# Reordering of the mixer's conv, pooling and pointwise stages across PE, ACT and DVE, with the PSUM group plan to match

A Trainium2 kernel in raw Bass, reviewed for correctness before it was run.

## The reference

~~~python
import jax
import jax.numpy as jnp
from jax import lax
import numpy as np
D_MODEL = 1024
BATCH = 1
SEQ = 256
DEPTH = 2
DEC_BATCH = 8
DEC_SEQ = 8
PAST_LEN = 2048
PAGE_SIZE = 128
N_META = 16
MIX_WIDTH = D_MODEL
POOL_WIDTH = MIX_WIDTH // 2
CONV_WIDTH = MIX_WIDTH - POOL_WIDTH
POOL_WINDOWS = (2, 4, 8, 16)
N_POOL_GROUPS = len(POOL_WINDOWS)
POOL_GROUP = POOL_WIDTH // N_POOL_GROUPS
POOL_BUF = max(POOL_WINDOWS) - 1
CONV_KERNEL = 31
CONV_BUF = CONV_KERNEL - 1
IN_COLS = POOL_WIDTH + 2 * CONV_WIDTH
D_FF = ((8 * D_MODEL // 3 + 255) // 256) * 256
N_EXPERTS = 8
TOP_K = 2
EXPERT_FF = 7 * D_MODEL // 2
N_DENSE = (DEPTH + 1) // 2
N_MOE = DEPTH // 2
RMS_EPS = 1e-6
LN_EPS = 1e-5
kernel_name = 'hybrid_pool_conformer_conv_decoder_step'
def _rmsnorm(x, g):
    xf = x.astype(jnp.float32)
    y = xf * lax.rsqrt(jnp.mean(xf * xf, axis=-1, keepdims=True) + RMS_EPS)
    return (y * g.astype(jnp.float32)).astype(x.dtype)
def _layernorm(x, g, b):
    xf = x.astype(jnp.float32)
    mu = jnp.mean(xf, axis=-1, keepdims=True)
    var = jnp.mean(jnp.square(xf - mu), axis=-1, keepdims=True)
    y = (xf - mu) * lax.rsqrt(var + LN_EPS)
    return (y * g.astype(jnp.float32) + b.astype(jnp.float32)).astype(x.dtype)
def _pool_mixer(u_past, u_new, start_pos, w_grp, scale):
    n_past = u_past.shape[1]
    ext = jnp.concatenate([u_past.astype(u_new.dtype), u_new], axis=1)
    length = ext.shape[1]
    cs = jnp.cumsum(ext.astype(jnp.float32), axis=1)
    cs0 = jnp.pad(cs, ((0, 0), (1, 0), (0, 0)))
    rows = jnp.arange(n_past, length)
    pos = start_pos + rows
    pooled = []
    for g, win in enumerate(POOL_WINDOWS):
        ch = slice(g * POOL_GROUP, (g + 1) * POOL_GROUP)
        lo = jnp.maximum(rows + 1 - win, 0)
        s = cs0[:, rows + 1, ch] - cs0[:, lo, ch]
        cnt = jnp.minimum(pos + 1, win).astype(jnp.float32)
        pooled.append(s / cnt[None, :, None])
    pooled = jnp.concatenate(pooled, axis=-1) - u_new.astype(jnp.float32)
    b, t, _ = u_new.shape
    pg = pooled.astype(u_new.dtype).reshape(b, t, N_POOL_GROUPS, POOL_GROUP)
    out = jnp.einsum('btgc,gcd->btgd', pg, w_grp).reshape(b, t, POOL_WIDTH) * scale
    return out, ext[:, length - POOL_BUF:]
def _conv_module(a_past, z, dw_w, dw_b, ln_g, ln_b, pw_w):
    v = z[..., :CONV_WIDTH] * jax.nn.sigmoid(z[..., CONV_WIDTH:])
    ext = jnp.concatenate([a_past.astype(v.dtype), v], axis=1)
    y = lax.conv_general_dilated(
        ext, dw_w[:, None, :].astype(v.dtype), window_strides=(1,), padding='VALID',
        dimension_numbers=('NWC', 'WIO', 'NWC'), feature_group_count=CONV_WIDTH) + dw_b
    y = jax.nn.silu(_layernorm(y, ln_g, ln_b))
    return y @ pw_w, ext[:, ext.shape[1] - CONV_BUF:]
def _swiglu(x, wg, wu, wd):
    return (jax.nn.silu(x @ wg) * (x @ wu)) @ wd
def _moe(x, router_w, wg, wu, wd):
    b, t, d = x.shape
    xf = x.reshape(b * t, d)
    logits = (xf @ router_w).astype(jnp.float32)
    top_val, top_idx = lax.top_k(logits, TOP_K)
    gates = jax.nn.softmax(top_val, axis=-1)
    combine = jnp.sum(jax.nn.one_hot(top_idx, N_EXPERTS, dtype=jnp.float32) * gates[..., None], axis=1)
    y = jnp.zeros((b * t, d), jnp.float32)
    for e in range(N_EXPERTS):
        y = y + combine[:, e:e + 1] * _swiglu(xf, wg[e], wu[e], wd[e]).astype(jnp.float32)
    return y.astype(x.dtype).reshape(b, t, d)
def _trunk(h, pool_pasts, conv_pasts, pool_start, norm1_g, w_in, pool_w, pool_scale, conv_dw_w, conv_dw_b,
           conv_ln_g, conv_ln_b, conv_pw_w, w_out, norm2_g, ffn_w_gate, ffn_w_up, ffn_w_down,
           router_w, moe_w_gate, moe_w_up, moe_w_down):
    new_pool, new_conv = [], []
    for l in range(DEPTH):
        hn = _rmsnorm(h, norm1_g[l])
        u = hn @ w_in[l]
        pool_out, pool_buf = _pool_mixer(pool_pasts[l], u[..., :POOL_WIDTH], pool_start, pool_w[l], pool_scale[l])
        conv_out, conv_buf = _conv_module(conv_pasts[l], u[..., POOL_WIDTH:], conv_dw_w[l], conv_dw_b[l],
                                          conv_ln_g[l], conv_ln_b[l], conv_pw_w[l])
        h = h + jnp.concatenate([pool_out, conv_out], axis=-1) @ w_out[l]
        hn = _rmsnorm(h, norm2_g[l])
        if l % 2 == 0:
            i = l // 2
            h = h + _swiglu(hn, ffn_w_gate[i], ffn_w_up[i], ffn_w_down[i])
        else:
            i = l // 2
            h = h + _moe(hn, router_w[i], moe_w_gate[i], moe_w_up[i], moe_w_down[i])
        new_pool.append(pool_buf)
        new_conv.append(conv_buf)
    return h, jnp.stack(new_pool), jnp.stack(new_conv)
def setup_inputs(seed: int = 0) -> dict:
    key = jax.random.key(seed)
    ks = jax.random.split(key, 24)
    f32 = jnp.float32
    def nrm(k, shape, scale):
        return jax.random.normal(k, shape, f32) * scale
    return {
        'x_prompt': nrm(ks[0], (BATCH, SEQ, D_MODEL), 1.0),
        'x_sample': nrm(ks[1], (DEC_BATCH, DEC_SEQ, D_MODEL), 1.0),
        'state_pool': nrm(ks[2], (DEPTH, DEC_BATCH, POOL_BUF, POOL_WIDTH), 1.0),
        'state_conv': nrm(ks[3], (DEPTH, DEC_BATCH, CONV_BUF, CONV_WIDTH), 0.5),
        'meta_tokens': nrm(ks[4], (N_META, D_MODEL), 1.0),
        'norm1_g': 1.0 + nrm(ks[5], (DEPTH, D_MODEL), 0.02),
        'w_in': nrm(ks[6], (DEPTH, D_MODEL, IN_COLS), D_MODEL ** -0.5),
        'pool_w': nrm(ks[7], (DEPTH, N_POOL_GROUPS, POOL_GROUP, POOL_GROUP), POOL_GROUP ** -0.5),
        'pool_scale': 1.0 + nrm(ks[8], (DEPTH, POOL_WIDTH), 0.02),
        'conv_dw_w': nrm(ks[9], (DEPTH, CONV_KERNEL, CONV_WIDTH), CONV_KERNEL ** -0.5),
        'conv_dw_b': nrm(ks[10], (DEPTH, CONV_WIDTH), 0.02),
        'conv_ln_g': 1.0 + nrm(ks[11], (DEPTH, CONV_WIDTH), 0.02),
        'conv_ln_b': nrm(ks[12], (DEPTH, CONV_WIDTH), 0.02),
        'conv_pw_w': nrm(ks[13], (DEPTH, CONV_WIDTH, CONV_WIDTH), CONV_WIDTH ** -0.5),
        'w_out': nrm(ks[14], (DEPTH, MIX_WIDTH, D_MODEL), MIX_WIDTH ** -0.5),
        'norm2_g': 1.0 + nrm(ks[15], (DEPTH, D_MODEL), 0.02),
        'ffn_w_gate': nrm(ks[16], (N_DENSE, D_MODEL, D_FF), D_MODEL ** -0.5),
        'ffn_w_up': nrm(ks[17], (N_DENSE, D_MODEL, D_FF), D_MODEL ** -0.5),
        'ffn_w_down': nrm(ks[18], (N_DENSE, D_FF, D_MODEL), D_FF ** -0.5),
        'router_w': nrm(ks[19], (N_MOE, D_MODEL, N_EXPERTS), D_MODEL ** -0.5),
        'moe_w_gate': nrm(ks[20], (N_MOE, N_EXPERTS, D_MODEL, EXPERT_FF), D_MODEL ** -0.5),
        'moe_w_up': nrm(ks[21], (N_MOE, N_EXPERTS, D_MODEL, EXPERT_FF), D_MODEL ** -0.5),
        'moe_w_down': nrm(ks[22], (N_MOE, N_EXPERTS, EXPERT_FF, D_MODEL), EXPERT_FF ** -0.5),
        'final_norm_g': 1.0 + nrm(ks[23], (D_MODEL,), 0.02),
    }
def reference(x_prompt, x_sample, state_pool, state_conv, meta_tokens, norm1_g, w_in, pool_w, pool_scale,
              conv_dw_w, conv_dw_b, conv_ln_g, conv_ln_b, conv_pw_w, w_out, norm2_g, ffn_w_gate, ffn_w_up,
              ffn_w_down, router_w, moe_w_gate, moe_w_up, moe_w_down, final_norm_g):
    weights = (norm1_g, w_in, pool_w, pool_scale, conv_dw_w, conv_dw_b, conv_ln_g, conv_ln_b, conv_pw_w,
               w_out, norm2_g, ffn_w_gate, ffn_w_up, ffn_w_down, router_w, moe_w_gate, moe_w_up, moe_w_down)
    b = x_prompt.shape[0]
    meta = jnp.broadcast_to(meta_tokens[None].astype(x_prompt.dtype), (b, N_META, D_MODEL))
    hp = jnp.concatenate([meta, x_prompt], axis=1)
    zp = jnp.zeros((DEPTH, b, 0, POOL_WIDTH), x_prompt.dtype)
    zc = jnp.zeros((DEPTH, b, CONV_BUF, CONV_WIDTH), x_prompt.dtype)
    hp, new_pool_p, new_conv_p = _trunk(hp, zp, zc, 0, *weights)
    y_prompt = _rmsnorm(hp[:, N_META:], final_norm_g)
    hs, new_pool_s, new_conv_s = _trunk(x_sample, state_pool, state_conv, PAST_LEN - POOL_BUF, *weights)
    y_sample = _rmsnorm(hs, final_norm_g)
    return (y_prompt, y_sample, new_pool_p, new_conv_p, new_pool_s, new_conv_s)
_drawn_inputs = setup_inputs
def setup_inputs(seed=0):
    import zlib
    import numpy as np
    out = dict(_drawn_inputs(seed))
    spreads = {}
    factors = {}
    for name, (base, spread) in spreads.items():
        noise = np.random.default_rng([zlib.crc32(name.encode()), seed]).standard_normal(out[name].shape)
        drawn = base * np.exp(spread * noise) if base else spread * noise
        out[name] = jnp.asarray(drawn.astype(out[name].dtype))
    for name, factor in factors.items():
        out[name] = (out[name] * factor).astype(out[name].dtype)
    return out
~~~

## The kernel before

This version passed the check below.

Parts that the change does not touch are left out, as marked.

~~~python
import math
from contextlib import ExitStack
import concourse.bass as bass
from concourse import mybir
F32 = mybir.dt.float32
F32R = mybir.dt.float32r
I32 = mybir.dt.int32
U32 = mybir.dt.uint32
ALU = mybir.AluOpType
ACT = mybir.ActivationFunctionType
AX = mybir.AxisListType
ds = bass.ds
P = 128
MM_BANKS = 6
RAW = 6
SPLIT = 3
SLOT = 2048
RSQRT_SEED = float(0x5F1FFFF9)
def hybrid_trunk(nc, x_prompt, x_sample, state_pool, state_conv, meta_tokens, norm1_g, w_in, pool_w,
                 pool_scale, conv_dw_w, conv_dw_b, conv_ln_g, conv_ln_b, conv_pw_w, w_out, norm2_g,
                 ffn_w_gate, ffn_w_up, ffn_w_down, router_w, moe_w_gate, moe_w_up, moe_w_down,
                 final_norm_g, y_prompt, y_sample, pool_p, conv_p, pool_s, conv_s):
    D = x_prompt.shape[2]
    SEQ, META = x_prompt.shape[1], meta_tokens.shape[0]
    DB, DS = x_sample.shape[0], x_sample.shape[1]
    L = w_in.shape[0]
    PW = state_pool.shape[3]
    CW = state_conv.shape[3]
    PB, CB = state_pool.shape[2], state_conv.shape[2]
    TAPS = conv_dw_w.shape[1]
    FF = ffn_w_gate.shape[2]
    NE = router_w.shape[2]
    EF = moe_w_gate.shape[3]
    KD = D // P
    TP = META + SEQ
    T = TP + DB * DS
    TT = T // 3
    KC = CW // P
    NG = PW // P
    NFT = FF // P
    WINDOWS = [2 << g for g in range(NG)]
    assert (L, KD, KC, NG, T % 3) == (2, 8, 4, 4, 0) and TT <= P
    PSEG, CSEG = PB + TP, CB + TP
    PS1, CS1 = PB + DS, CB + DS
    PEXT, CEXT = PSEG + DB * PS1, CSEG + DB * CS1
    HB = DB // 2
    WIN_ORDER = [2, 4, 3, 5, 1, 0]
    POOL_ORDER = (2, 3, 0, 1)
    BLK = 32
    NB = P // BLK
    STEPS = 8
    XW = CSEG + 2
    XN = TP + NB * (STEPS - 1)
    TAPW = NB * STEPS
    ZERO = P - BLK
    VAR_AT = ((0, 1, 2), (1, 1, 5))
    WARM = (12, 10)
    W_AT, D_AT = (0, 1, 2, 4, 6, 9), (3, 5, 7, 8)
    S_POOL_W, S_PW, S_OUT = 10, 11, 12
    MIX_SLOTS = 16
    DOWN_PARTS = [[6, 6, 5, 5], [6, 6, 5, 5], [8, 8, 6], [8, 8, 6]]
    FFN_BASE = MIX_SLOTS
    N_GU = 2 * (FF // 256)
    DOWN_BASE = FFN_BASE + N_GU
    MIX_BASE = [0, DOWN_BASE + sum(len(x) for x in DOWN_PARTS)]
    MOE_BASE = MIX_BASE[1] + MIX_SLOTS
    NJ = EF // 512
    ES = 6 * NJ
    assert ES % RAW == 0
    CHUNKS = NE + 6
    def gate_slot(j):
        return 0 if j == 0 else 6 * j - 2
    def up_slot(j):
        return gate_slot(j) + 2
    def down_slot(j):
        return 6 * j + 8 if j < NJ - 1 else 6 * j + 4
    def turn_slot(j):
        return gate_slot(1) if j == 0 else down_slot(j - 1)
    HALF_DONE = (5, KD - 1)
    GROUP = {}
    def plan(*names):
        for name in names:
            GROUP[name] = len(GROUP)
    plan(*[("x", k) for k in range(KD // 2)], ("params",), *[("x", k) for k in range(KD // 2, KD)])
    for l in range(L):
        plan(*[("win", l, 2 * s + i) for s in WIN_ORDER[:2] for i in (0, 1)])
        plan(("past_pool", l), ("past_conv", l, 0), ("past_conv", l, 1))
        plan(*[("win", l, 2 * WIN_ORDER[2] + i) for i in (0, 1)])
        plan(*[("win", l, 2 * WIN_ORDER[3] + i) for i in (0, 1)], ("conv", l, 0), ("conv", l, 1))
        plan(*[("win", l, 2 * WIN_ORDER[4] + i) for i in (0, 1)], ("conv", l, 2), ("conv", l, 3))
        plan(*[("win", l, g) for g in POOL_ORDER[2:]], *[("pool", l, g) for g in POOL_ORDER[:2]])
        plan(*[("pw", l, m) for m in range(KC)], *[("pool", l, g) for g in POOL_ORDER[2:]])
        for m in range(KD):
            plan(("wout", l, m))
            if l == 1 and m in HALF_DONE:
                plan(*[("htok", t, HALF_DONE.index(m)) for t in range(3)])
        plan(*[("state", l, i) for i in range(5)])
        if l == 0:
            plan(*[("gu", u, i) for u in range(FF // 256) for i in range(4)])
            plan(*[("down", m) for m in range(KD)])
    N_GROUPS = len(GROUP)
    xg = nc.dram_tensor("xg", (CHUNKS * P, D), F32, kind="Internal").ap()
    obuf = nc.dram_tensor("obuf", ((CHUNKS + 1) * P, D), F32, kind="Internal").ap()
    shifted = nc.dram_tensor("shifted", (L * KC, P, XW), F32, kind="Internal").ap()
    last_row = nc.dram_tensor("last_row", (T,), F32, kind="Internal").ap()
    xg_chunks = xg.rearrange("(c p) d -> c p d", p=P)
    obuf_chunks = obuf.rearrange("(c p) d -> c p d", p=P)
    with ExitStack() as ctx:
        def sem(name):
            return ctx.enter_context(nc.semaphore(name))
        def sb(name, shape, dt=F32, at=ctx):
            return at.enter_context(nc.sbuf_tensor(name, shape, dt))
# ... lines 113 to 225 left out
        ps = ctx.enter_context(nc.psum_tensor("ps", [P, 8, 512], F32))
        SUM_BANK, TOKEN_SUMS = ps[:, 6, 0:T], ps[0:TT, 7, 0:3]
        SLOT_SUM = ps[:, 7, 64:65]
        TAP_BANK = ps[:, 6, 0:L * KC * TAPS]
        TAP_BLOCKS = ps[:, 7, P:P + NB * L * KC * STEPS].rearrange("p (g o n) -> p g o n", g=NB, o=L * KC)
        G_, U_, T_, X0, X1 = (ps[:, i, :] for i in (0, 1, 2, 6, 5))
        D_ = ps[:, 3:5, :]
        LAST_BANKS = [ps[:, i, :] for i in (0, 1, 2, 5, 6, 7)]
# ... lines 234 to 292 left out
        PIECES = token_pieces()
        SRC = {"meta": meta_tokens, "prompt": x_prompt[0], "sample": x_sample.rearrange("a b d -> (a b) d")}
        DST = {"prompt": y_prompt[0], "sample": y_sample.rearrange("a b d -> (a b) d")}
        def store_tiles(eng, half):
            cols = slice(D // 2 * half, D // 2 * (half + 1))
            for t, r, m, name, row in PIECES:
                if name != "meta":
                    eng.wait_ge(fin_out, 2 * t + half + 1)
                    eng.dma_start(DST[name][row:row + m, cols], yt[r:r + m, t, cols]).then_inc(stored, 16)
        def samples(ap):
            return ap.rearrange("p (b t) -> p b t", b=DB)
# ... lines 304 to 308 left out
        SUMS = {name: i for i, name in enumerate(
# ... lines 310 to 334 left out
        SLOTS = dense_slots()
# ... lines 336 to 345 left out
        M_ORDER = (*POOL_ORDER[:2], *range(NG, KD), *POOL_ORDER[2:])
# ... lines 347 to 374 left out
        DENSE_USED, W_BASE = dense_used()
        PASS_USED = [None] * ES
# ... lines 377 to 380 left out
        W_PASS = PASS_USED.count(None)
        N_W = 0
# ... lines 383 to 434 left out
        def _(sp):
            def reuse(n):
                sp.wait_ge(lo_done, n - RAW + 1)
            for i, (t, r, m, name, row) in enumerate(PIECES):
                sp.dma_start(x_tok[r:r + m, t, :], SRC[name][row:row + m, :]
                             ).then_inc(x_landed if i >= len(PIECES) - 2 else x_first, 16)
            def turn_tiles(l, half):
                tiles = (2 * half, 2 * half + 1)
# ... lines 443 to 453 left out
            for n, (src, nk, ncol) in enumerate(SLOTS):
# ... lines 455 to 459 left out
                if n >= RAW:
                    reuse(n)
                    if is_diag(n - RAW):
                        _, l, c = SLOTS[n - RAW][0]
                        sp.wait_ge(mm_done, GROUP[("conv", l, c)] + 1)
                dst = raw[:, n % RAW, 0:nk * ncol].rearrange("p (k n) -> p k n", k=nk)
                if n == 0:
# ... lines 467 to 523 left out
        def _(pool):
# ... lines 525 to 556 left out
            def mixer_layer(l):
# ... lines 558 to 579 left out
                for g in POOL_ORDER:
                    pool.wait_ge(evac, GROUP[("win", l, g)] + 1)
                    src, shift = pool_ext[:, g, :], 1
                    for s in range(g + 1):
# ... lines 584 to 598 left out
                    pool.sem_inc(pooled, 1)
                pool.wait_ge(ln_lo, KC * (l + 1))
                for g in range(NG):
                    link(nc.gpsimd.tensor_copy(samples(z[:, g, 0:DB * PB]),
# ... lines 603 to 608 left out
                else:
                    pool.wait_ge(mm_done, GROUP[("pool", 1, POOL_ORDER[-1])] + 1)
                    for i, g in enumerate((norm2_g[1:2, :], final_norm_g.rearrange("(a d) -> a d", a=1))):
                        pool.dma_start(gb[:, i, :], g.broadcast_to([TT, D])
                                       ).then_inc(gb_landed, 16)
                if l:
                    pool.wait_ge(mm_done, GROUP[("conv", 1, KC - 1)] + 1)
                    link(nc.gpsimd.memset(before, 0.0))
                    link(nc.gpsimd.affine_select(out=before, in_=before, compare_op=ALU.is_ge, fill=1.0,
# ... lines 618 to 641 left out
            for t in range(3):
                for k in (0, 1):
                    nc.gpsimd.indirect_dma_start(
                        out=xg, out_offset=bass.IndirectOffsetOnAxis(ap=row_i[:, t, k:k + 1], axis=0),
                        in_=hs[:, t, :], in_offset=None).then_inc(x_sent, 16)
            pool.wait_ge(x_sent, 16 * 6)
            pool.sem_inc(x_rows, 1)
# ... lines 649 to 684 left out
            pool.wait_ge(last_landed, 16)
            nc.gpsimd.tensor_scalar(sel_t[:].rearrange("s (t p) -> s t p", t=3), last_bc.rearrange("s (p t) -> s t p", t=3), slot_id[:, 0:1], None, ALU.is_equal).then_inc(sel_t_done, 1)
            pool.wait_ge(o_early, 1)
            for i in (0, 1):
# ... lines 689 to 697 left out
        FU = FF // 256
        LOOPS = FU // 3
# ... lines 700 to 712 left out
        def _(act):
# ... lines 714 to 727 left out
            def mixer_layer(l):
                b = MIX_BASE[l]
                if l == 0:
# ... lines 731 to 735 left out
                    act.dma_start(rw[:], router_w[0].rearrange("(k p) e -> p k e", p=P)).then_inc(rw_landed, 16)
                split_to(b + W_AT[2])
                split_to(b + W_AT[3])
                def past_rows():
                    act.wait_ge(evac, GROUP[("past_pool", l)])
# ... lines 741 to 751 left out
                def conv_with_bias(c):
                    act.wait_ge(evac, GROUP[("conv", l, c)])
                    act.wait_ge(mm_done, GROUP[("conv", l, c)] + 1)
                    nc.scalar.activation(y[:, c, 0:TP], ps[:, GROUP[("conv", l, c)] % MM_BANKS, 0:TP], ACT.Identity,
                                         bias=col(l, DWB, c)).then_inc(y_prompt_ready, 1)
                    act.wait_ge(y_prompt_ready, KC * l + c + 1)
                    act.sem_inc(evac, 1)
                def gated(half):
                    for i in (0, 1):
                        c = 2 * half + i
                        act.wait_ge(z_scaled, KC * l + c + 1)
                        nc.scalar.activation(z[:, 2 + i, :], z[:, 2 + i, :], ACT.Tanh, scale=0.5
                                             ).then_inc(tanh_done, 1)
                def pooled_high(g):
                    q = POOL_ORDER.index(g)
                    act.wait_ge(pooled, NG * l + q + 1)
                    nc.scalar.activation(pooled_at(g)[0], y_pool[:, g, :], ACT.Copy).then_inc(pooled_hi, 1)
                past_rows()
                gated(0)
                if l == 0:
                    act.wait_ge(taps_spread, 1)
                    nc.scalar.activation(tap_cols[:].rearrange("p o (g n) -> p g o n", g=NB), TAP_BLOCKS, ACT.Copy
                                         ).then_inc(tap_cols_done, 1)
                split_to(b + W_AT[4])
                gated(1)
                conv_with_bias(0)
                conv_with_bias(1)
                def m_high(name, k, scale):
                    act.wait_ge(mm_done, GROUP[name] + 1)
                    nc.scalar.activation(m_hi[:, k, :], ps[:, GROUP[name] % MM_BANKS, 0:T], ACT.Copy, scale=scale
                                         ).then_inc(m_hi_done, 1)
                split_to(b + W_AT[5])
                conv_with_bias(2)
                conv_with_bias(3)
                pooled_high(POOL_ORDER[0])
                split_to(b + S_POOL_W)
                pooled_high(POOL_ORDER[1])
                split_to(b + S_PW)
                for c in range(KC):
                    act.wait_ge(ln_centred, KC * l + c + 1)
                    nc.scalar.activation(z[:, c, :], y[:, c, :], ACT.Square).then_inc(ln_sq, 1)
                for c in range(KC):
                    act.wait_ge(ln_scaled, KC * l + c + 1)
                    step[0] += 1
                    nc.scalar.activation(z[:, c, :], y[:, c, :], ACT.Silu, scale=col(l, LNG, c), bias=col(l, LNB, c)
                                         ).then_inc(act_step, 1)
                    act.wait_ge(act_step, step[0])
                    if c == 0:
                        act.wait_ge(mm_done, GROUP[("win", l, 2 * WIN_ORDER[-1] + 1)] + 1)
                    nc.scalar.activation(x_hi[:, c, :], z[:, c, :], ACT.Copy).then_inc(ln_act, 1)
                for g in POOL_ORDER[:2]:
                    m_high(("pool", l, g), g, col(l, PSC, g))
                split_to(b + S_OUT)
                pooled_high(POOL_ORDER[2])
                for m in range(KC):
                    if m == KC - 1:
                        pooled_high(POOL_ORDER[3])
                    m_high(("pw", l, m), NG + m, 1.0)
                for g in POOL_ORDER[2:]:
                    m_high(("pool", l, g), g, col(l, PSC, g))
                for s in range(4):
                    split_to(b + S_OUT + 2 + s)
                    if l == 0:
                        x_hi_parts(1, 0, NG2, (2 * s, 2 * s + 1))
# ... lines 816 to 826 left out
            nc.scalar.activation(w_hi[:, 0, half:SLOT], raw[:, 0, half:SLOT], ACT.Copy).then_inc(hi_done, 1)
            split_at[0] = 1
            x_hi_parts(0, 0, NG1, range(KD // 2, KD))
            mixer_layer(0)
# ... lines 831 to 853 left out
            mixer_layer(1)
            def token_squares(dump, tiles, ready, done):
                for t, i in tiles:
                    ready(t, i)
                    nc.scalar.activation(dump(t, i), yt[:, t, 512 * i:512 * (i + 1)], ACT.Square,
                                         accum_out=nt[0:TT, t, 2 + i:3 + i]).then_inc(done, 1)
            token_squares(lambda t, i: hn[:, t, 512:1024], [(t, 0) for t in range(3)], lambda t, i: act.wait_ge(evac, GROUP[("htok", t, 0)] + 1), hn_sq)
            act.wait_ge(evac, GROUP[("htok", 0, 1)])
            for t in range(3):
                act.wait_ge(mm_done, GROUP[("htok", t, 1)] + 1)
                nc.scalar.activation(yt[:, t, 512:1024], ps[0:TT, GROUP[("htok", t, 1)] % MM_BANKS, :], ACT.Copy
                                     ).then_inc(evac, 1)
            token_squares(lambda t, i: og[:, 0, t, 0:512], [(t, 1) for t in range(3)], lambda t, i: act.wait_ge(evac, GROUP[("htok", t, 1)] + 1), hn_sq)
            for i, (_, rows) in enumerate(state_dsts(1)):
                name = ("state", 1, i)
# ... lines 869 to 884 left out
            def expert_pass(p):
                def after(i):
                    for j in range(NJ):
                        c = p * NJ + j
                        if i == gate_slot(j) + 1:
                            act.wait_ge(g_done, c + 1)
                            act.wait_ge(e_f, c + 1)
                            act.wait_ge(scale_ready, 1 if isinstance(p, int) else 2)
                            nc.scalar.activation(act_s[:], G_, ACT.Silu, scale=slot_scale[:, 0:1]).then_inc(e_silu, 1)
                        if i == turn_slot(j):
# ... lines 895 to 937 left out
            token_squares(lambda t, i: hn[:, t, 512 * i:512 * (i + 1)], [(t, i) for i in (0, 1) for t in range(3)],
                          lambda t, i: act.wait_ge(y_added, 6 + 3 * i + t + 1), fin_sq)
            store_tiles(act, 1)
        @block.vector
        def _(dve):
# ... lines 943 to 1007 left out
            def mixer_layer(l):
                b = MIX_BASE[l]
                def conv_samples(c, halves=(0, 1)):
                    taps = tap_rows[:, l * KC + c, 0:TAPS].unsqueeze(1).unsqueeze(1).broadcast_to([P, HB, DS, TAPS])
                    prod_s = scratch[:].rearrange("p k t -> p (k t)")[:, T:T + HB * DS * TAPS].rearrange(
# ... lines 1013 to 1023 left out
                if l == 0:
# ... lines 1025 to 1028 left out
                    rstd_by_token(("norm", 0), D, 1e-6)
                split_to(b + W_AT[2])
                if l:
                    rstd_by_token(("norm", 2 * l), D, 1e-6)
                dve.wait_ge(sums_done, SUMS[("spread norm", 2 * l)] + 1)
                link(nc.vector.tensor_copy(rstd[:], SUM_BANK))
                dve.sem_inc(sums_read, 1)
                def value(half, outs=(0, 1)):
                    for i in outs:
                        g = ("win", l, 2 * WIN_ORDER[2 * half] + i)
                        made(g)
                        nc.vector.scalar_tensor_tensor(z[:, i, :], bank(g)[:, 0:T], 0.5, rstd[:], ALU.mult, ALU.mult
                                                       ).then_inc(evac, 1)
                def gate(half, outs=(0, 1)):
                    for i in outs:
                        g = ("win", l, 2 * WIN_ORDER[2 * half + 1] + i)
                        made(g)
                        link(nc.vector.tensor_tensor(z[:, 2 + i, :], bank(g)[:, 0:T], rstd[:], ALU.mult))
# ... lines 1047 to 1058 left out
                def pool_in(s, i):
                    g = 2 * WIN_ORDER[s] + i
                    made(("win", l, g))
                    link(nc.vector.tensor_tensor(pool_ext[:, g, PB:PSEG], bank(("win", l, g))[:, 0:TP],
                                                 rstd[:, 0:TP], ALU.mult))
                    nc.vector.tensor_tensor(samples(pool_ext[:, g, PSEG:PEXT])[:, :, PB:PS1],
                                            samples(bank(("win", l, g))[:, TP:T]), samples(rstd[:, TP:T]),
                                            ALU.mult).then_inc(evac, 1)
                value(0)
                gate(0)
                dve.wait_ge(ext_zero, l + 1)
                dve.wait_ge(evac, GROUP[("past_conv", l, 1)] + 1)
                gated(0)
                split_to(b + W_AT[3])
                value(1, (0,))
                conv_samples(0, (0,))
                value(1, (1,))
                conv_samples(0, (1,))
                gate(1)
                gated(1)
                split_to(b + W_AT[4])
                conv_samples(1)
                dve.wait_ge(evac, GROUP[("conv", l, 1)] + 1)
                pool_in(4, 0)
                pool_in(4, 1)
                conv_samples(2)
                conv_samples(3)
                def pooled_low(g):
                    hi, lo = pooled_at(g)
                    dve.wait_ge(pooled_hi, NG * l + POOL_ORDER.index(g) + 1)
                    nc.vector.tensor_tensor(lo, y_pool[:, g, :], hi.bitcast(F32), ALU.subtract).then_inc(pooled_lo, 1)
                def m_low(name, k, scale=None):
                    dve.wait_ge(m_hi_done, KD * l + M_ORDER.index(k) + 1)
                    src, hi = bank(name)[:, 0:T], m_hi[:, k, :].bitcast(F32)
                    ins = (nc.vector.tensor_tensor(m_lo[:, k, :], src, hi, ALU.subtract) if scale is None else
                           nc.vector.scalar_tensor_tensor(m_lo[:, k, :], src, scale, hi, ALU.mult, ALU.subtract))
                    ins.then_inc(evac, 1)
                n = b + W_AT[5]
                r, hi, lo = parts(n)
                half = SLOT // 2
                def low_half(i, ready):
                    cols = slice(half * i, half * (i + 1))
                    nc.vector.tensor_tensor(lo[:, cols], r[:, cols], hi[:, cols].bitcast(F32), ALU.subtract).then_inc(ready, 1)
                split_to(n - 1)
                dve.wait_ge(hi_done, n + 1)
                low_half(0, pool_half_lo)
                low_half(1, lo_done)
                dve.wait_ge(sums_done, SUMS[("mean", l)] + 1)
                for c in range(KC):
                    nc.vector.scalar_tensor_tensor(y[:, c, :], SUM_BANK, -1.0 / CW, y[:, c, :], ALU.mult, ALU.add
                                                   ).then_inc(ln_centred, 1)
                split_at[0] = n + 1
                dve.wait_ge(ln_centred, KC * (l + 1))
                dve.sem_inc(sums_read, 1)
                split_to(b + S_PW)
                for g in POOL_ORDER[:2]:
                    pooled_low(g)
                rstd_by_token(("var", l), CW, 1e-5)
                dve.wait_ge(evac, GROUP[("conv", l, KC - 1)] + 1)
                pool_in(5, 0)
                dve.wait_ge(sums_done, SUMS[("spread var", l)] + 1)
                for c in range(KC):
                    nc.vector.tensor_tensor(y[:, c, :], y[:, c, :], SUM_BANK, ALU.mult).then_inc(ln_scaled, 1)
                pool_in(5, 1)
                for c in range(KC):
                    dve.wait_ge(ln_act, KC * l + c + 1)
                    nc.vector.tensor_tensor(x_lo[:, c, :], z[:, c, :], x_hi[:, c, :].bitcast(F32), ALU.subtract
                                            ).then_inc(ln_lo, 1)
                dve.sem_inc(sums_read, 1)
                for g in POOL_ORDER[:2]:
                    m_low(("pool", l, g), g, col(l, PSC, g))
                split_to(b + S_OUT)
                pooled_low(POOL_ORDER[2])
                for m in range(KC):
                    if m == KC - 1:
                        pooled_low(POOL_ORDER[3])
                    m_low(("pw", l, m), NG + m)
                for g in POOL_ORDER[2:]:
                    m_low(("pool", l, g), g, col(l, PSC, g))
                split_to(b + S_OUT + 1)
                for s in range(4):
                    for i in (0, 1):
# ... lines 1141 to 1153 left out
                    if s < 3:
                        split_to(b + S_OUT + 2 + s)
                    if l == 1 and s == 2:
                        for i in (0, 1):
# ... lines 1158 to 1160 left out
                    if l == 0 and s == 1:
                        dve.wait_ge(rw_landed, 16)
                        for k in range(KD):
                            nc.vector.tensor_scalar(rwg[:, k, :], rw[:, k, :], col(1, NG2, k), None, ALU.mult).then_inc(rwg_done, 1)
                if l == 0:
                    copy_states(0)
# ... lines 1167 to 1405 left out
        def _(pe):
            def bank(name):
                return ps[:, GROUP[name] % MM_BANKS, :]
            def group(name):
                q = GROUP[name]
                if q >= MM_BANKS:
                    pe.wait_ge(evac, q - MM_BANKS + 1)
                return ps[:, q % MM_BANKS, :]
            def mm3(out, a_hi, a_lo, b_hi, b_lo, start, stop):
                nc.tensor.matmul(out, a_hi, b_hi, start=start, stop=False)
                nc.tensor.matmul(out, a_hi, b_lo, start=False, stop=False)
                return nc.tensor.matmul(out, a_lo, b_hi, start=False, stop=stop)
            def dense_slot(n, ncol):
                size = slot_size(n)
                _, hi, lo = parts(n, size)
                return (x.rearrange("p (k n) -> p k n", n=ncol) for x in (hi, lo))
            def sums(name, rhs, ready, count):
                i = SUMS[name]
                if i:
                    pe.wait_ge(sums_read, i)
                for c, x in enumerate(rhs):
                    pe.wait_ge(ready, count(c))
                    ins = nc.tensor.matmul(SUM_BANK, ones[:], x, start=(c == 0), stop=(c == len(rhs) - 1))
                ins.then_inc(sums_done, 1)
            def token_sums(name, x, ready, count):
                if SUMS[name]:
                    pe.wait_ge(sums_read, SUMS[name])
                pe.wait_ge(ready, count)
                for t in range(3):
                    ins = nc.tensor.matmul(TOKEN_SUMS[:, t:t + 1], x[:, TT * t:TT * (t + 1)], ones[:, 0:1],
# ... lines 1436 to 1457 left out
            keep_busy(WARM[1])
            def project(name_of, n, i, ncol, k_ready, between=None):
                out = group(name_of)
                hi, lo = dense_slot(n, ncol)
# ... lines 1462 to 1485 left out
            def mixer_layer(l):
                b = MIX_BASE[l]
                def w_in_slot(s, halves=(0, 1), between=None):
                    n = b + W_AT[s]
                    split_ready(n)
                    for i in halves:
                        ready = (lambda k: pe.wait_ge(x_lo_done, KD * 2 * l + k + 1)) if s == 0 and i == 0 else None
                        project(("win", l, 2 * WIN_ORDER[s] + i), n, i, 256, ready, between)
                if l == 0:
# ... lines 1495 to 1514 left out
                    ins.then_inc(taps_turned, 1)
                else:
                    w_in_slot(0)
                    token_sums(("norm", 2 * l), sqs, sq_ready, 2 * l)
# ... lines 1519 to 1523 left out
                n_rows = DB * PB
                out = group(("past_pool", l))
                for g in range(NG):
                    ins = nc.tensor.transpose(out[:, n_rows * g:n_rows * (g + 1)], state_io[:, 0, P * g:P * (g + 1)],
                                              ident[0:n_rows, 0:n_rows])
                ins.then_inc(mm_done, 1)
                for i in (0, 1):
                    out = group(("past_conv", l, i))
                    for c in (0, 1):
                        for hb in (0, 1):
# ... lines 1534 to 1545 left out
                                                   start=i == 0, stop=i == NB - 1)
                    ins.then_inc(taps_spread, 1)
                w_in_slot(2)
                def mean_of(c):
                    pe.wait_ge(y_ready, KC * l + c + 1)
                    pe.wait_ge(y_prompt_ready, KC * l + c + 1)
                    return nc.tensor.matmul(SUM_BANK, ones[:], y[:, c, :], start=(c == 0), stop=(c == KC - 1))
                def conv_tile(c):
                    out = group(("conv", l, c))
                    pe.wait_ge(blocks_done, KC * l + c + 1)
                    pe.wait_ge(e_turned[c], 16 * NB * (l + 1))
                    for r in range(STEPS):
                        for g in range(NB):
                            ins = nc.tensor.matmul(out[BLK * g:BLK * (g + 1), 0:TP], blocks[:, c, STEPS * g + r, :],
                                                   x_turned(l, c)[:, g, NB * r:NB * r + TP], start=r == 0,
                                                   stop=r == STEPS - 1, tile_position=(0, BLK * g))
                    ins.then_inc(mm_done, 1)
                w_in_slot(3)
                conv_tile(0)
                conv_tile(1)
                w_in_slot(4)
                conv_tile(2)
                conv_tile(3)
                def pool_map(g):
                    out = group(("pool", l, g))
                    hi, lo = dense_slot(b + S_POOL_W, P)
                    pe.wait_ge(pooled_lo, NG * l + POOL_ORDER.index(g) + 1)
                    x = pooled_at(g)
                    mm3(out[:, 0:T], hi[:, g, :], lo[:, g, :], x[0], x[1], True, True).then_inc(mm_done, 1)
                pe.wait_ge(sums_read, SUMS[("mean", l)])
                for c in range(KC):
                    ins = mean_of(c)
                ins.then_inc(sums_done, 1)
                def square_sums():
                    pe.wait_ge(sums_read, SUMS[("var", l)])
                    for c in range(KC):
                        pe.wait_ge(ln_sq, KC * l + c + 1)
                        for t in range(3):
                            ins = nc.tensor.matmul(TOKEN_SUMS[:, t:t + 1], z[:, c, TT * t:TT * (t + 1)], ones[:, 0:1],
                                                   start=(c == 0 and t == 0), stop=(c == KC - 1 and t == 2))
                    ins.then_inc(sums_done, 1)
                n = b + W_AT[5]
                outs = [group(("win", l, 2 * WIN_ORDER[5] + i)) for i in (0, 1)]
                hi, lo = dense_slot(n, 256)
                for q in (0, 1):
                    if q:
                        split_ready(n)
                    else:
                        pe.wait_ge(pool_half_lo, l + 1)
                    for i in (0, 1):
                        cols = slice(P * i, P * (i + 1))
                        for k in range(q * KD // 2, (q + 1) * KD // 2):
                            if (q, i, k) == VAR_AT[0]:
                                square_sums()
                            if (q, i, k) == VAR_AT[1]:
                                spread(("spread var", l), 2 * l + 2)
                            ins = mm3(outs[i][:, 0:T], hi[:, k, cols], lo[:, k, cols], x_hi[:, k, :], x_lo[:, k, :],
                                      k == 0, k == KD - 1)
                        if q:
                            ins.then_inc(mm_done, 1)
                split_ready(b + S_POOL_W)
                for g in POOL_ORDER[:2]:
                    pool_map(g)
                split_ready(b + S_PW)
                for m in range(KC):
                    ready = (lambda k: pe.wait_ge(ln_lo, KC * l + k + 1)) if m == 0 else None
                    project(("pw", l, m), b + S_PW, m, CW, ready)
                for g in POOL_ORDER[2:]:
                    pool_map(g)
                def logits(k):
                    pe.wait_ge(evac, GROUP[("wout", 1, k)] + 1)
                    if k == 0:
                        pe.wait_ge(rwg_done, KD)
                        pe.wait_ge(sums_read, SUMS[("spread var", 1)] + 1)
                    for t in range(3):
                        ins = nc.tensor.matmul(ps[0:TT, 6, NE * t:NE * (t + 1)], h[:, k, TT * t:TT * (t + 1)],
                                               rwg[:, k, :], start=(k == 0 and t == 0), stop=(k == KD - 1 and t == 2))
                    return ins
                for s in range(4):
                    split_ready(b + S_OUT + s)
                    hi, lo = dense_slot(b + S_OUT + s, 256)
                    for i in (0, 1):
                        out = group(("wout", l, 2 * s + i))
                        for k in M_ORDER:
                            if s == 0 and i == 0:
                                pe.wait_ge(evac, GROUP[("pool", l, k) if k < NG else ("pw", l, k - NG)] + 1)
                            cols = slice(P * i, P * (i + 1))
                            ins = mm3(out[:, 0:T], hi[:, k, cols], lo[:, k, cols], m_hi[:, k, :], m_lo[:, k, :],
                                      k == M_ORDER[0], k == M_ORDER[-1])
                        ins.then_inc(mm_done, 1)
# ... lines 1636 to 1642 left out
                    if l == 1 and m in HALF_DONE:
                        i = HALF_DONE.index(m)
                        for t in range(3):
                            out = group(("htok", t, i))
                            for k in range(4):
                                ins = nc.tensor.transpose(out[0:TT, P * k:P * (k + 1)],
# ... lines 1649 to 1652 left out
            mixer_layer(0)
            sums(("norm", 1), [sqs], sq_ready, lambda c: 1)
            pe.wait_ge(x_lo_done, KD * 2)
            def gate_up(i, uu):
                u = i * 3 + uu
                for s in (0, 1):
                    pe.wait_ge(lo_done, u * 2 + (FFN_BASE + s + 1))
                    hi, lo = dense_slot(FFN_BASE + 2 * uu + s, 256)
                    for x in (0, 1):
                        pe.wait_ge(evac, u * 4 + (GU0 + 2 * s + x - MM_BANKS + 1))
# ... lines 1663 to 1721 left out
            def expert_pass(p):
# ... lines 1723 to 1728 left out
                def hidden(j, slot0, out, done):
                    for half in (0, 1):
# ... lines 1731 to 1735 left out
                        for k in range(4):
                            kk = 4 * half + k
                            ins = mm3(out, xg_hi[:, kk, :], xg_lo[:, kk, :], hi[:, k, :], lo[:, k, :], kk == 0, kk == 7)
                        ins.then_inc(done if half else w_used, 1)
                        if i == turn_slot(0):
                            turn(0)
                def down(j):
# ... lines 1743 to 1745 left out
                    for half in (0, 1):
# ... lines 1747 to 1750 left out
                        for k, d in ([(k, d) for d in (0, 1) for k in (0, 1)] if last else
# ... lines 1752 to 1756 left out
                            if last and (k, d) == (1, 0):
                                ins.then_inc(d_half, 1)
                        ins.then_inc(d_done if j == NJ - 1 and half else w_used, 1)
                        if j < NJ - 1 and half == 0:
                            turn(j + 1)
# ... lines 1762 to 1791 left out
_INS = ['x_prompt', 'x_sample', 'state_pool', 'state_conv', 'meta_tokens', 'norm1_g', 'w_in', 'pool_w', 'pool_scale',
        'conv_dw_w', 'conv_dw_b', 'conv_ln_g', 'conv_ln_b', 'conv_pw_w', 'w_out', 'norm2_g', 'ffn_w_gate', 'ffn_w_up',
        'ffn_w_down', 'router_w', 'moe_w_gate', 'moe_w_up', 'moe_w_down', 'final_norm_g']
def kernel(**inputs):
# ... lines 1796 to 1801 left out
    for name in _INS:
        a = _np.ascontiguousarray(inputs[name])
        arrays[f"in_{name}_dram"] = a
        args.append(nc.dram_tensor(f"in_{name}_dram", a.shape, _mybir.dt.from_np(a.dtype), kind="ExternalInput").ap())
# ... lines 1806 to 1810 left out
    for i, shape in enumerate(outs):
        args.append(nc.dram_tensor(f"out_{i}_dram", tuple(shape), _mybir.dt.float32, kind="ExternalOutput").ap())
# ... lines 1813 to 1816 left out
~~~

## The change

The mixer runs the projection of slot `W_AT[4]` directly after that of slot `W_AT[3]`, then all four depthwise conv tiles together, so that PE has dense work while the conv inputs arrive. ACT splits the pool and pointwise weights earlier, and DVE the pool weights. The DVE sample convolutions are interleaved in halves with the evacuation of the pool projections. The pointwise projection now handles two output banks at a time and walks the contraction outermost, so it can start on each normalised channel tile as soon as that tile is ready.

~~~diff
--- before.py
+++ after.py
@@ -85,10 +85,9 @@
     for l in range(L):
         plan(*[("win", l, 2 * s + i) for s in WIN_ORDER[:2] for i in (0, 1)])
         plan(("past_pool", l), ("past_conv", l, 0), ("past_conv", l, 1))
         plan(*[("win", l, 2 * WIN_ORDER[2] + i) for i in (0, 1)])
-        plan(*[("win", l, 2 * WIN_ORDER[3] + i) for i in (0, 1)], ("conv", l, 0), ("conv", l, 1))
-        plan(*[("win", l, 2 * WIN_ORDER[4] + i) for i in (0, 1)], ("conv", l, 2), ("conv", l, 3))
+        plan(*[("win", l, 2 * WIN_ORDER[s] + i) for s in (3, 4) for i in (0, 1)], *[("conv", l, c) for c in range(KC)])
         plan(*[("win", l, g) for g in POOL_ORDER[2:]], *[("pool", l, g) for g in POOL_ORDER[:2]])
         plan(*[("pw", l, m) for m in range(KC)], *[("pool", l, g) for g in POOL_ORDER[2:]])
         for m in range(KD):
             plan(("wout", l, m))
@@ -779,18 +778,17 @@
                 def m_high(name, k, scale):
                     act.wait_ge(mm_done, GROUP[name] + 1)
                     nc.scalar.activation(m_hi[:, k, :], ps[:, GROUP[name] % MM_BANKS, 0:T], ACT.Copy, scale=scale
                                          ).then_inc(m_hi_done, 1)
-                split_to(b + W_AT[5])
+                split_to(b + S_POOL_W)
                 conv_with_bias(2)
+                split_to(b + S_PW)
                 conv_with_bias(3)
-                pooled_high(POOL_ORDER[0])
-                split_to(b + S_POOL_W)
-                pooled_high(POOL_ORDER[1])
-                split_to(b + S_PW)
                 for c in range(KC):
                     act.wait_ge(ln_centred, KC * l + c + 1)
                     nc.scalar.activation(z[:, c, :], y[:, c, :], ACT.Square).then_inc(ln_sq, 1)
+                for g in POOL_ORDER[:2]:
+                    pooled_high(g)
                 for c in range(KC):
                     act.wait_ge(ln_scaled, KC * l + c + 1)
                     step[0] += 1
                     nc.scalar.activation(z[:, c, :], y[:, c, :], ACT.Silu, scale=col(l, LNG, c), bias=col(l, LNB, c)
@@ -1073,17 +1071,18 @@
                 value(1, (0,))
                 conv_samples(0, (0,))
                 value(1, (1,))
                 conv_samples(0, (1,))
-                gate(1)
+                gate(1, (0,))
+                split_to(b + W_AT[4])
+                gate(1, (1,))
                 gated(1)
-                split_to(b + W_AT[4])
-                conv_samples(1)
-                dve.wait_ge(evac, GROUP[("conv", l, 1)] + 1)
+                conv_samples(1, (0,))
                 pool_in(4, 0)
+                conv_samples(1, (1,))
                 pool_in(4, 1)
                 conv_samples(2)
-                conv_samples(3)
+                conv_samples(3, (0,))
                 def pooled_low(g):
                     hi, lo = pooled_at(g)
                     dve.wait_ge(pooled_hi, NG * l + POOL_ORDER.index(g) + 1)
                     nc.vector.tensor_tensor(lo, y_pool[:, g, :], hi.bitcast(F32), ALU.subtract).then_inc(pooled_lo, 1)
@@ -1102,13 +1101,15 @@
                 split_to(n - 1)
                 dve.wait_ge(hi_done, n + 1)
                 low_half(0, pool_half_lo)
                 low_half(1, lo_done)
+                split_at[0] = n + 1
+                conv_samples(3, (1,))
+                split_to(b + S_POOL_W)
                 dve.wait_ge(sums_done, SUMS[("mean", l)] + 1)
                 for c in range(KC):
                     nc.vector.scalar_tensor_tensor(y[:, c, :], SUM_BANK, -1.0 / CW, y[:, c, :], ALU.mult, ALU.add
                                                    ).then_inc(ln_centred, 1)
-                split_at[0] = n + 1
                 dve.wait_ge(ln_centred, KC * (l + 1))
                 dve.sem_inc(sums_read, 1)
                 split_to(b + S_PW)
                 for g in POOL_ORDER[:2]:
@@ -1560,13 +1561,11 @@
                                                    x_turned(l, c)[:, g, NB * r:NB * r + TP], start=r == 0,
                                                    stop=r == STEPS - 1, tile_position=(0, BLK * g))
                     ins.then_inc(mm_done, 1)
                 w_in_slot(3)
-                conv_tile(0)
-                conv_tile(1)
                 w_in_slot(4)
-                conv_tile(2)
-                conv_tile(3)
+                for c in range(KC):
+                    conv_tile(c)
                 def pool_map(g):
                     out = group(("pool", l, g))
                     hi, lo = dense_slot(b + S_POOL_W, P)
                     pe.wait_ge(pooled_lo, NG * l + POOL_ORDER.index(g) + 1)
@@ -1606,11 +1605,20 @@
                 split_ready(b + S_POOL_W)
                 for g in POOL_ORDER[:2]:
                     pool_map(g)
                 split_ready(b + S_PW)
-                for m in range(KC):
-                    ready = (lambda k: pe.wait_ge(ln_lo, KC * l + k + 1)) if m == 0 else None
-                    project(("pw", l, m), b + S_PW, m, CW, ready)
+                hi, lo = dense_slot(b + S_PW, CW)
+                for pair in range(0, KC, 2):
+                    outs = [group(("pw", l, m)) for m in (pair, pair + 1)]
+                    for k in range(KC):
+                        if pair == 0:
+                            pe.wait_ge(ln_lo, KC * l + k + 1)
+                        for i in (0, 1):
+                            cols = slice(P * (pair + i), P * (pair + i + 1))
+                            ins = mm3(outs[i][:, 0:T], hi[:, k, cols], lo[:, k, cols], x_hi[:, k, :], x_lo[:, k, :],
+                                      k == 0, k == KC - 1)
+                            if k == KC - 1:
+                                ins.then_inc(mm_done, 1)
                 for g in POOL_ORDER[2:]:
                     pool_map(g)
                 def logits(k):
                     pe.wait_ge(evac, GROUP[("wout", 1, k)] + 1)
~~~

## The check

The check is the build for the chip, then a run in the instruction-level simulator with its race detector on. The run must end, and the outputs must be finite and agree with the reference within bounds. The ways it can end:

A. it passes
B. a data race: two accesses to the same memory (SBUF, PSUM or DRAM) that nothing orders, a PSUM bank conflict among them
C. a semaphore race: a wait that different increments can meet, or an increment or clear that is not ordered with a wait and can change what the wait sees
D. deadlock or hang: instructions wait on each other for ever, whether the build finds the cycle, the simulator stops, or the run times out
E. NaN or inf turns up in an output or on the way
F. wrong values: finite, but they differ from the reference by more than the check allows
G. a read of memory that was never written or still holds another tile's data, or an access out of bounds
H. the build refuses the kernel: no space, an operand or instruction that the hardware rules do not allow, or a check of the builder such as low-precision accumulation
I. the chip stops the program with an error

## The review, before the run

**Group numbers and banks.** In layer 0, `x` and `params` take groups 0–8, and everything through WIN_ORDER[2] ends at 17.
- The new plan is win10 = 18, win11 = 19, win2 = 20, win3 = 21, conv0..3 = 22..25, win0/1 = 26/27, pool2/3 = 28/29, pw0..3 = 30..33.
- Only the pairs (conv0, conv1) and (win2, win3) trade places. The total is unchanged, so layer 1 starts at the same number and the FFN keeps its numbering.
- PE's program order (slots 3 and 4, then `for c in range(KC): conv_tile(c)`) follows the plan, so `mm_done` still counts in group order.

**`evac`, incremented by both DVE and ACT.** This is the main semaphore risk, because the DVE wait on conv1 was deleted.
- DVE now evacuates 16, 17 (`value(1)`), 18, 19 (`gate(1)`) and 20, 21 (`pool_in(4, …)`) in its own order.
- ACT's `conv_with_bias(0)` waits for `evac >= 22`, and its next three calls wait for 23, 24 and 25.
- DVE's `pool_in(5, 0)` still waits for conv3, which is 26.
- The increments therefore remain a single chain, and the deleted wait is not needed under the new plan.

**Bank reuse.** conv0 uses bank 4 and needs `evac >= 17`. conv2 uses bank 0 and needs 19. win0/win1 need 21 and 22. pw0/pw1 need 25 and 26, which are conv2 and conv3. pw2/pw3 need 27 and 28. DVE issues `pool_in(5, 1)` before any `ln_lo`, so the second pair cannot block.

**Raw and split rings.**
- Slot b+9 reuses diagonal slot b+3 and waits for conv0. Slot b+11 reuses b+5 and waits for conv1. Conv2 and conv3 gate only b+13 and b+14.
- ACT now splits b+10 before evacuating conv2, and b+11 before evacuating conv3. Neither load needs those evacuations.
- Over three split buffers, b+10 replaces b+4 (groups 18, 19) and b+11 replaces b+2 (groups 16, 17). PE finishes both before the convs.

**Cycles.**
- DVE's `split_to(b + W_AT[4])` inside `gate(1)` needs ACT's split of b+6, which precedes ACT's `gated(1)`. No cycle.
- The mean needs `conv_samples(3, (1,))`, which follows the split of b+9. That needs conv0 finished and ACT past `conv_with_bias(1)`, neither of which needs the mean.
- `pooled_high` now follows the Squares. Those need only `ln_centred`, which DVE raises before `pooled_low`. The Silu that waits on `ln_scaled` comes after `pooled_high` on ACT.

**DVE split bookkeeping.** `split_at[0] = n + 1` now sits directly after the two `low_half` calls. The next `split_to(b + S_POOL_W)` handles only b+10, and the later one only b+11. `lo_done` gets one increment per slot.

**Half calls.** `conv_samples(0, (0,))` and `(0, (1,))` were already used separately, so one `y_ready` per tile is established. `gate` already takes `outs`, and ACT waits on `z_scaled` per tile.

**Pointwise pairs.** `dense_slot(b + S_PW, CW)` gives four k-rows of 512 columns, and `cols` selects block `pair + i`. Each output has its own bank with its own `start`/`stop`. The Trainium skill's PSUM page says a first matmul clears bits only in its own bank, so alternating two banks is sound. `mm_done` rises once per output, in order. In layer 0, the tiles of `x_hi`/`x_lo` that the pointwise projection reads are rewritten only after pw3 is evacuated.

**Least trust: Pool's pooling of g = 2, 3.** It now starts at `evac >= 21`, so it is no longer ordered after conv tiles 0 and 1. If `y_pool` or Pool's temporaries shared storage with `blocks`, that would be a race; the declarations are not shown.
- Overlap with the `prod_s` scratch is ruled out, because the old code already ran this pooling alongside `conv_samples(2)` and `(3)`.
- Squares may now overwrite `z` before `pooled` is seen. `y_pool` cannot be `z`, since the old `pooled_low` already ran unordered with the Squares. Temporaries in `z` are unlikely, since pooling of g = 0, 1 already ran unordered with the Silu writes.

**Numerics.** Each output's accumulation order is the same. No new region is read before it is written.

Chances: A 83%, B 7%, C 2%, D 4%, E 0.5%, F 2%, G 0.5%, H 0.5%, I 0.5%.

Forecast: A

## The result

The version passed the check. It also gave the right result on a Trainium2 chip.

## Which parts matter

Each of these was run through the same check:

- the change without its part at lines 89 to 90 (from `plan(*[("win", l, 2 * WIN_ORDER[3] + i) for i in (0, 1)], ("conv", l, `) of the kernel before: failed with a data race ("PsumBankConflict: PSUM bank conflict (core 0): PE WRITE(ps) and the earlier Activation READ(ps) both use PSUM bank 2, partitions 0-31, and nothing orders them: the earlier instruction is Activation instruction #38 and engine PE is only synchronized with Activation instructions through #35. Two engines may not access one 2048-byte PSUM bank within the same 32-partition quadrant at the same time, reads included and whether or not their bytes overlap (here partitions 0-127 on Activation and 0-31 on PE): the bank is one single-ported RAM per partition and th")
- the change without its part at lines 793 to 1085 (from `for c in range(KC):`) of the kernel before: deadlocked ("DeadlockException: Deadlock detected! / simulate(): machine quiescent with 16 timeline(s) still parked — deadlock: /   core 0 I-1017: parked on SemWait { wait: SyncWait { sync_type: semaphore, id: 110, ant_name: Some("evac"), wait_mode: sem_ge_imm, wait_value: Some(21), wait_reg: None }, receive_overhead_ns: 35 }")
- the change without its part at lines 1564 to 1612 (from `conv_tile(0)`) of the kernel before: failed with a data race ("PsumBankConflict: PSUM bank conflict (core 0): PE WRITE(ps) and the earlier DVE READ(ps) both use PSUM bank 2, partitions 0-31, and nothing orders them: the earlier instruction is DVE instruction #58 and engine PE is only synchronized with DVE instructions through #49. Two engines may not access one 2048-byte PSUM bank within the same 32-partition quadrant at the same time, reads included and whether or not their bytes overlap (here partitions 0-127 on DVE and 0-127 on PE): the bank is one single-ported RAM per partition and the hardware does not arbitra")

## Why

The change keeps three orders in step: the `plan(...)` numbering, PE's program order, and the order in which DVE and ACT raise `evac`. A consumer waits for `mm_done` to reach `GROUP[name] + 1`, so the numbering is also the completion protocol. Three runs, each with one part of the change left out, test the three legs.

**Numbering.** In layer 0 the old plan gives conv0 = 20, conv1 = 21, win2 = 22, win3 = 23. The new plan gives win2 = 20, win3 = 21, conv0..3 = 22..25.
- With the old plan and the new PE order, win2 is the group that brings `mm_done` to 21.
- ACT's `conv_with_bias(0)` waits for exactly 21, so it may read bank 20 % 6 = 2 before conv0 is written there.
- The run reported an Activation read on partitions 0-127 against a PE write on partitions 0-31, both in bank 2. That fits `ps[:, GROUP[("conv", l, c)] % MM_BANKS, 0:TP]` against `out[BLK * g:BLK * (g + 1), 0:TP]` for g = 0.

**PE order.** With the old PE order and the new plan, conv0 brings `mm_done` to 21.
- By the numbering, `pool_in(4, 0)` needs 21 for win2, so DVE reads bank 2 before the projection writes it. The body of `made` is left out above.
- The run reported a DVE read and a PE write in bank 2, both on partitions 0-127, which fits a projection. That run also restored the old `pw` loop, whose group order is unchanged.

**The `evac` chain.** On DVE, `gate(1)` brings `evac` to 20. The old code then waits on `dve.wait_ge(evac, GROUP[("conv", l, 1)] + 1)`, which is 24 under the new plan, and only afterwards runs `pool_in(4, 0)` and `pool_in(4, 1)`, which would give 21 and 22.
- ACT's `conv_with_bias(0)` waits for 22 before it adds its own increment. DVE therefore waits for increments that depend on its own later code.
- The run with this part left out deadlocked with a wait of 21 parked on `evac`. That value fits Pool's `pool.wait_ge(evac, GROUP[("win", l, g)] + 1)` for g = 2.
- The same run also lacked the re-inserted `pooled_high` loop. That is not what stopped it first: DVE reaches `pooled_low` only after the `mean` sums, which need `y_prompt_ready` from ACT and so an `evac` past 21.
- Under the new numbering the wait could thus not stay ahead of the `pool_in(4, …)` calls.

**Other places, closed by the code and the passing run.**
- `pooled_high` sits before the Silu loop. DVE runs `pooled_low` before it raises `ln_scaled`. Placed after Silu, ACT would wait on `ln_scaled` while DVE waited on `pooled_hi`, a cycle (not run).
- `split_at[0] = n + 1` moved ahead of the new `split_to(b + S_POOL_W)`. Left behind, that call would start from a stale position (not run; `split_to` is left out above).
- The paired `pw` loop holds two groups open, in different banks, and raises `mm_done` in group order. pw2 and pw3 need `evac` 27 and 28, which come from `pool_in(5, 0)` and `pool_in(5, 1)`. DVE issues both before any `ln_lo`.

**Not settled.** No run isolates the earlier ACT splits, the move of `conv_samples(3, (1,))`, or the paired `pw` loop. That Pool's earlier pooling of groups 2 and 3 is harmless rests on the pass alone, since its buffers are declared in lines left out.

## On a chip

The chip run gave the right result, so nothing known is left open here. By the PSUM page of the Trainium skill, a collision takes two engines accessing one bank at the same time, and accesses that nothing orders need not meet in a given run, so one good chip run would not by itself show that every bank is ordered. The simulator's race detector carries that part.

## The review in hindsight

The forecast was right. The deciding step was to recompute the group numbers, observe that "Only the pairs (conv0, conv1) and (win2, win3) trade places", check PE's program order against them, and follow `evac` as one chain across DVE and ACT. The left-out runs break these three legs, one each.

One statement was right but could have gone further: "the deleted wait is not needed under the new plan". With conv1 = 23 that line waits for 24, ahead of the `pool_in` calls that supply 21 and 22, so keeping it there deadlocks. The review had the numbers to say so: it lists ACT's wait of 22 for conv0 and DVE's evacuation of 20 and 21.

The place it trusted least, Pool's earlier pooling, did no harm, though no run examines it separately.

## What to carry to other kernels

Where one counter marks the completion of numbered groups, and a second one, also waited on by group number, their evacuation, a change to the issue order must move the numbering, the producer's order and the consumers' order together. Leaving the numbering or the producer's order behind let an engine read a PSUM bank before its own group was written; leaving the consumer's order behind deadlocked. After a renumbering, recompute every wait derived from `GROUP`, with or without the `+ 1`: a kept wait can now ask for increments that its own engine issues later, and that deadlocks.
